# Batched x·yᵀ kernel: raw buffer and semaphore allocation, scheduling context closed after the first loads, hand-written semaphore cleanup at the end

A Trainium2 kernel in Tile, reviewed for correctness before it was run.

## The reference

~~~python
import numpy as np
def setup_inputs():
    batch, n_heads, seq_t, seq_s, channels = 8, 12, 512, 512, 64
    return {
        "x": np.random.randn(batch, n_heads, seq_t, channels).astype(np.float32),
        "y": np.random.randn(batch, n_heads, seq_s, channels).astype(np.float32),
    }
def reference(x: np.ndarray, y: np.ndarray) -> np.ndarray:
    return np.einsum('bhtc,bhsc->bhts', x, y).astype(np.float32)
import numpy as _np_drawn
_drawn = setup_inputs
def setup_inputs():
    _np_drawn.random.seed(105514959)
    return _drawn()
~~~

## The kernel before

This version passed the check below.

~~~python
from contextlib import ExitStack
import concourse.bass as bass
import concourse.tile as tile
from concourse import bass_utils, mybir
from concourse._compat import with_exitstack
@with_exitstack
def kernel_body(
    ctx: ExitStack,
    tc: tile.TileContext,
    x: bass.AP,
    y: bass.AP,
    out: bass.AP,
):
    nc = tc.nc
    B, H, T, C = x.shape
    _, _, S, _ = y.shape
    P = 128
    G = 16
    Q = P // G
    R = T // Q
    NG = B * H // G
    NH = 2 * NG
    V = G // 4
    K = 8
    E = R // K
    D = 32
    SLOTS = 5
    fp32 = mybir.dt.float32
    bf16 = mybir.dt.bfloat16
    u32 = mybir.dt.uint32
    COPY = mybir.ActivationFunctionType.Copy
    assert C == 2 * D and S == T and R == 2 * D and Q * V == D
    xv = x.rearrange("b h t c -> (b h t c)").rearrange("(g p n) -> g p n", p=P, n=R * C)
    yv = y.rearrange("b h t c -> (b h t c)").rearrange("(g p n) -> g p n", p=P, n=R * C)
    ov = out.rearrange("b h t s -> (b h t s)").rearrange(
        "(o u h q n) -> o h q u n", u=2, h=V, q=Q * E, n=K * S
    )
    sb = ctx.enter_context(tc.tile_pool(name="sb", bufs=1))
    ps = ctx.enter_context(tc.tile_pool(name="ps", bufs=1, space=bass.MemoryType.PSUM))
    slots = [sb.tile([P, K * S], fp32, name=f"slot{i}") for i in range(SLOTS)]
    xks = [sb.tile([P, R, C], bf16, name=f"xk{i}") for i in range(NG - 1)]
    ybs = [[sb.tile([P, R // 2 * D], u32, name=f"yb{h}{i}") for i in range(NG - 1 + h)] for h in range(2)]
    xbs = [sb.tile([P, K * E * D], u32, name=f"xb{half}") for half in range(2)]
    xTs = [sb.tile([P, K * D * E], u32, name=f"xT{i}") for i in range(2)]
    yTs = [sb.tile([P, D * R // 2], u32, name=f"yT{i}") for i in range(2)]
    pms = [ps.tile([P, 4, S], fp32, name=f"pm{i}") for i in range(2)]
    engines = {"act": nc.scalar, "dve": nc.vector, "pool": nc.gpsimd, "pe": nc.tensor, "sp": nc.sync}
    sems, ticks, known, snaps, writer, readers = {}, {}, {e: {} for e in engines}, {}, {}, {}
    def need(name, points):
        best = {}
        for p, v in points:
            if known[name].get(p, 0) < v:
                best[p] = max(best.get(p, 0), v)
        for p, v in list(best.items()):
            if any(snaps[q, w].get(p, 0) >= v for q, w in best.items() if q != p):
                del best[p]
        for p, v in best.items():
            engines[name].wait_ge(sems[p], v)
            known[name][p] = v
            for q, w in snaps[p, v].items():
                known[name][q] = max(known[name].get(q, 0), w)
    def emit(name, make, reads=(), writes=(), dma=None):
        points = [writer[r] for r in (*reads, *writes) if r in writer]
        points += [v for w in writes for v in readers.get(w, ())]
        if name == "pool" and name in ticks:
            points.append((name, ticks[name]))
        need(name, points)
        p, step = (name, 1) if dma is None else (f"dma{dma}", 16)
        if p not in sems:
            sems[p] = tc.alloc_semaphore(p)
        make().then_inc(sems[p], step)
        at = (p, ticks.get(p, 0) + step)
        ticks[p] = at[1]
        snaps[at] = {**known[name], p: at[1]}
        if dma is None:
            snaps[at][name] = at[1]
        for r in reads:
            readers.setdefault(r, []).append(at)
        for w in writes:
            writer[w], readers[w] = at, []
    made_slots, loaded, later, late = [], {}, [], (V * NH - V - 1, V * NH - 1)
    in_front = ["dve", "pool", "dve", "act"]
    def copy(name, dst, src, reads, writes):
        emit(
            name,
            lambda: nc.scalar.activation(dst, src, COPY)
            if name == "act"
            else engines[name].tensor_copy(dst, src),
            reads,
            writes,
        )
    def both(i):
        return [("slot", i, 0), ("slot", i, 1)]
    def slot():
        made_slots.append(len(made_slots) % SLOTS)
        return made_slots[-1]
    def load(n):
        i = loaded[n] = slot()
        emit(
            "sp",
            lambda: nc.sync.dma_start(slots[i], (yv if n % 2 else xv)[n // 2]),
            writes=both(i),
            dma=i,
        )
    def compress(n):
        i = loaded.pop(n)
        g = n // 2
        if n % 2 == 0:
            xk = g % (NG - 1)
            dst = xks[xk].rearrange("p r c -> p (r c)")
            copy("act", dst, slots[i], both(i), [("xk", xk)])
            return
        ys = slots[i].rearrange("p (r c) -> p r c", c=C)
        for half in range(2):
            b = g % (NG - 1 + half)
            yv2 = ybs[half][b].bitcast(bf16).rearrange("p (j c w) -> p j w c", j=R // 2, w=2)
            for ch in range(2):
                copy(
                    in_front[2 * half + ch],
                    yv2[ch * 64:(ch + 1) * 64],
                    ys[half * 64:(half + 1) * 64, :, ch * D:(ch + 1) * D].rearrange(
                        "p (j w) c -> p j w c", w=2
                    ),
                    both(i),
                    [("yb", half, b, ch)],
                )
    def mix(i, name, part):
        g, half = divmod(i, 2)
        ch, u = divmod(part, 2)
        lo = half * 64 + u * D
        xk = g % (NG - 1)
        xv2 = xbs[half].bitcast(bf16).rearrange("p (k e c u) -> p k e c u", k=K, e=E, u=2)
        copy(
            name,
            xv2[part * D:(part + 1) * D, :, :, :, u],
            xks[xk][lo:lo + D, :, ch * D:(ch + 1) * D].rearrange("p (e k) c -> p k e c", k=K),
            [("xk", xk)],
            [("xb", half, part)],
        )
    def transposes(i):
        g, half = divmod(i, 2)
        b = g % (NG - 1 + half)
        emit(
            "dve",
            lambda: nc.vector.transpose(
                xTs[half].rearrange("p (k r e) -> p k e r", k=K, e=E),
                xbs[half].rearrange("p (k e c) -> p k e c", k=K, e=E),
            ),
            [("xb", half, part) for part in range(4)],
            [("xT", half)],
        )
        emit(
            "dve",
            lambda: nc.vector.transpose(
                yTs[half].rearrange("p (r j) -> p j r", r=D),
                ybs[half][b].rearrange("p (j c) -> p j c", c=D),
            ),
            [("yb", half, b, ch) for ch in range(2)],
            [("yT", half)],
        )
    def products(o, k):
        i, h = divmod(o, V)
        xT = xTs[i % 2].bitcast(bf16).rearrange("p (k h m) -> p k h m", k=K, h=V)
        yT = yTs[i % 2].bitcast(bf16)
        for j in range(4):
            last = nc.tensor.matmul(
                pms[k // 4][:, j, :], xT[:, k + j, h, :], yT[:, h * S:(h + 1) * S],
                start=True, stop=True,
            )
        return last
    def by_act(o):
        return o % 3 == 2 or o >= V * NH - V
    def store(o, s):
        i, h = divmod(o, V)
        name = "act" if by_act(o) else "sp"
        emit(
            name,
            lambda: engines[name].dma_start(ov[i, h], slots[s]),
            reads=both(s),
            dma=s,
        )
    def result(o, s):
        ot = slots[s].rearrange("p (r s) -> p r s", s=S)
        for k in range(0, K, 4):
            pm = k // 4
            half = o // V % 2
            emit("pe", lambda: products(o, k), [("xT", half), ("yT", half)], [("pm", pm)])
            copy("dve" if o in late else "act", ot[:, k:k + 4, :], pms[pm], [("pm", pm)], [("slot", s, pm)])
            if k == 0:
                while later:
                    store(*later.pop())
        if by_act(o):
            later.append((o, s))
        else:
            store(o, s)
    def prepare(i):
        if i < NH:
            transposes(i)
        if i + 1 < NH:
            for part in range(4):
                mix(i + 1, "dve", part)
    with tc.tile_critical():
        load(0)
        for half, name in enumerate(("dve", "pool")):
            emit(
                name,
                lambda: engines[name].memset(xbs[half], 0.0),
                writes=[("xb", half, part) for part in range(4)],
            )
        need("sp", [("pool", 1)])
        for g in range(1, SLOTS):
            load(g)
        front = []
        for n in range(2 * NG):
            if n == 11:
                result(3, slot())
            compress(n)
            mix(n // 4, "pool", n % 4)
            if n == 4:
                transposes(0)
            if n < 5:
                load(n + SLOTS)
            elif n in (6, 8):
                load(n // 2 + 7)
            elif n < 10:
                front.append(slot())
            if n > 7 and n < 11:
                result(n - 8, front[n - 8])
            if n == 9:
                transposes(1)
        prepare(2)
        for o in range(V, V * NH):
            result(o, slot())
            if o % V == V - 1:
                prepare(o // V + 2)
        store(*later.pop())
        for i, name in enumerate(("dve", "pool", "dve", "pe", "act")):
            need(name, [(f"dma{i}", ticks[f"dma{i}"])])
_INS = ['x', 'y']
_OUTS = [((8, 12, 512, 512), 'float32')]
def kernel(**inputs):
    import numpy as _np
    import concourse.bacc as _bacc
    import concourse.tile as _tile
    from concourse import mybir as _mybir
    from concourse.bass_utils import run_bass_kernel_spmd as _run
    nc = _bacc.Bacc("TRN2", target_bir_lowering=False, num_devices=1)
    arrays, args = {}, []
    for name in _INS:
        a = _np.ascontiguousarray(inputs[name])
        if a.dtype.kind in "iu":
            a = a.astype(_np.int64)
        arrays[f"in_{name}_dram"] = a
        args.append(nc.dram_tensor(f"in_{name}_dram", a.shape, _mybir.dt.from_np(a.dtype), kind="ExternalInput").ap())
    for i, (shape, dtype) in enumerate(_OUTS):
        dt = _mybir.dt.from_np(_np.dtype(dtype))
        args.append(nc.dram_tensor(f"out_{i}_dram", shape, dt, kind="ExternalOutput").ap())
    with _tile.TileContext(nc) as tc:
        kernel_body(tc, *args)
    r = _run(nc, [arrays], core_ids=[0])
    got = tuple(r.results[0][f"out_{i}_dram"] for i in range(len(_OUTS)))
    return got[0]
~~~

## The change

The change takes SBUF, PSUM and semaphores straight from `nc` instead of from pools and `tc.alloc_semaphore`. Only the five first loads stay inside the scheduling context, which is then closed and compiled, so its closing drain and barrier overlap with the loads rather than standing at the end of the kernel. All remaining work is emitted directly, ordered by the kernel's own `emit`/`need` bookkeeping. At the end Pool waits for the final counts and clears the semaphores, all but one of them while the last store is still moving.

~~~diff
--- before.py
+++ after.py
@@ -34,17 +34,17 @@
     yv = y.rearrange("b h t c -> (b h t c)").rearrange("(g p n) -> g p n", p=P, n=R * C)
     ov = out.rearrange("b h t s -> (b h t s)").rearrange(
         "(o u h q n) -> o h q u n", u=2, h=V, q=Q * E, n=K * S
     )
-    sb = ctx.enter_context(tc.tile_pool(name="sb", bufs=1))
-    ps = ctx.enter_context(tc.tile_pool(name="ps", bufs=1, space=bass.MemoryType.PSUM))
-    slots = [sb.tile([P, K * S], fp32, name=f"slot{i}") for i in range(SLOTS)]
-    xks = [sb.tile([P, R, C], bf16, name=f"xk{i}") for i in range(NG - 1)]
-    ybs = [[sb.tile([P, R // 2 * D], u32, name=f"yb{h}{i}") for i in range(NG - 1 + h)] for h in range(2)]
-    xbs = [sb.tile([P, K * E * D], u32, name=f"xb{half}") for half in range(2)]
-    xTs = [sb.tile([P, K * D * E], u32, name=f"xT{i}") for i in range(2)]
-    yTs = [sb.tile([P, D * R // 2], u32, name=f"yT{i}") for i in range(2)]
-    pms = [ps.tile([P, 4, S], fp32, name=f"pm{i}") for i in range(2)]
+    def buffer(name, width, dtype):
+        return nc.alloc_sbuf_tensor(name, [P, width], dtype)[:, :]
+    slots = [buffer(f"slot{i}", K * S, fp32) for i in range(SLOTS)]
+    xks = [buffer(f"xk{i}", R * C, bf16) for i in range(NG - 1)]
+    ybs = [[buffer(f"yb{h}{i}", R // 2 * D, u32) for i in range(NG - 1 + h)] for h in range(2)]
+    xbs = [buffer(f"xb{half}", K * E * D, u32) for half in range(2)]
+    xTs = [buffer(f"xT{i}", K * D * E, u32) for i in range(2)]
+    yTs = [buffer(f"yT{i}", D * R // 2, u32) for i in range(2)]
+    pms = [nc.alloc_psum_tensor(f"pm{i}", [P, 4, S], fp32)[:, :, :] for i in range(2)]
     engines = {"act": nc.scalar, "dve": nc.vector, "pool": nc.gpsimd, "pe": nc.tensor, "sp": nc.sync}
     sems, ticks, known, snaps, writer, readers = {}, {}, {e: {} for e in engines}, {}, {}, {}
     def need(name, points):
         best = {}
@@ -66,9 +66,9 @@
             points.append((name, ticks[name]))
         need(name, points)
         p, step = (name, 1) if dma is None else (f"dma{dma}", 16)
         if p not in sems:
-            sems[p] = tc.alloc_semaphore(p)
+            sems[p] = nc.alloc_semaphore(p)
         make().then_inc(sems[p], step)
         at = (p, ticks.get(p, 0) + step)
         ticks[p] = at[1]
         snaps[at] = {**known[name], p: at[1]}
@@ -106,10 +106,9 @@
         i = loaded.pop(n)
         g = n // 2
         if n % 2 == 0:
             xk = g % (NG - 1)
-            dst = xks[xk].rearrange("p r c -> p (r c)")
-            copy("act", dst, slots[i], both(i), [("xk", xk)])
+            copy("act", xks[xk], slots[i], both(i), [("xk", xk)])
             return
         ys = slots[i].rearrange("p (r c) -> p r c", c=C)
         for half in range(2):
             b = g % (NG - 1 + half)
@@ -132,9 +131,9 @@
         xv2 = xbs[half].bitcast(bf16).rearrange("p (k e c u) -> p k e c u", k=K, e=E, u=2)
         copy(
             name,
             xv2[part * D:(part + 1) * D, :, :, :, u],
-            xks[xk][lo:lo + D, :, ch * D:(ch + 1) * D].rearrange("p (e k) c -> p k e c", k=K),
+            xks[xk].rearrange("p (e k c) -> p k e c", e=E, k=K)[lo:lo + D, :, :, ch * D:(ch + 1) * D],
             [("xk", xk)],
             [("xb", half, part)],
         )
     def transposes(i):
@@ -199,44 +198,49 @@
         if i + 1 < NH:
             for part in range(4):
                 mix(i + 1, "dve", part)
     with tc.tile_critical():
-        load(0)
-        for half, name in enumerate(("dve", "pool")):
-            emit(
-                name,
-                lambda: engines[name].memset(xbs[half], 0.0),
-                writes=[("xb", half, part) for part in range(4)],
-            )
-        need("sp", [("pool", 1)])
-        for g in range(1, SLOTS):
-            load(g)
-        front = []
-        for n in range(2 * NG):
-            if n == 11:
-                result(3, slot())
-            compress(n)
-            mix(n // 4, "pool", n % 4)
-            if n == 4:
-                transposes(0)
-            if n < 5:
-                load(n + SLOTS)
-            elif n in (6, 8):
-                load(n // 2 + 7)
-            elif n < 10:
-                front.append(slot())
-            if n > 7 and n < 11:
-                result(n - 8, front[n - 8])
-            if n == 9:
-                transposes(1)
-        prepare(2)
-        for o in range(V, V * NH):
-            result(o, slot())
-            if o % V == V - 1:
-                prepare(o // V + 2)
-        store(*later.pop())
-        for i, name in enumerate(("dve", "pool", "dve", "pe", "act")):
-            need(name, [(f"dma{i}", ticks[f"dma{i}"])])
+        for n in range(SLOTS):
+            load(n)
+    tc.close()
+    tc.compile()
+    for half, name in enumerate(("dve", "pool")):
+        emit(
+            name,
+            lambda: engines[name].memset(xbs[half], 0.0),
+            writes=[("xb", half, part) for part in range(4)],
+        )
+    front = []
+    for n in range(2 * NG):
+        if n == 11:
+            result(3, slot())
+        compress(n)
+        mix(n // 4, "pool", n % 4)
+        if n == 4:
+            transposes(0)
+        if n < 5:
+            load(n + SLOTS)
+        elif n in (6, 8):
+            load(n // 2 + 7)
+        elif n < 10:
+            front.append(slot())
+        if n > 7 and n < 11:
+            result(n - 8, front[n - 8])
+        if n == 9:
+            transposes(1)
+    prepare(2)
+    for o in range(V, V * NH):
+        result(o, slot())
+        if o % V == V - 1:
+            prepare(o // V + 2)
+    store(*later.pop())
+    last = f"dma{made_slots[-1]}"
+    others = [p for p in sems if p != last]
+    need("pool", [(p, ticks[p]) for p in others])
+    for p in others:
+        nc.gpsimd.sem_clear(sems[p])
+    need("pool", [(last, ticks[last])])
+    nc.gpsimd.sem_clear(sems[last])
 _INS = ['x', 'y']
 _OUTS = [((8, 12, 512, 512), 'float32')]
 def kernel(**inputs):
     import numpy as _np
~~~

## The check

The check is the build for the chip, then a run in the instruction-level simulator with its race detector on. The run must end, and the outputs must be finite and agree with the reference within bounds. The ways it can end:

A. it passes
B. a data race: two accesses to the same memory (SBUF, PSUM or DRAM) that nothing orders, a PSUM bank conflict among them
C. a semaphore race: a wait that different increments can meet, or an increment or clear that is not ordered with a wait and can change what the wait sees
D. deadlock or hang: instructions wait on each other for ever, whether the build finds the cycle, the simulator stops, or the run times out
E. NaN or inf turns up in an output or on the way
F. wrong values: finite, but they differ from the reference by more than the check allows
G. a read of memory that was never written or still holds another tile's data, or an access out of bounds
H. the build refuses the kernel: no space, an operand or instruction that the hardware rules do not allow, or a check of the builder such as low-precision accumulation
I. the chip stops the program with an error

## The review, before the run

**Semaphore cleanup (highest risk).** The old version left cleanup to the context. Now Pool runs `need("pool", [(p, ticks[p]) for p in others])` and clears `others`, and only afterwards waits for `last`. For each clear, every wait on that semaphore must be ordered before it.

Constants: V=4, NG=6, NH=12, so there are 48 results. The slots handed out are 12 loads, 3 in `front`, 1 for result 3 and 44 more, 60 in all. Results 43 to 47 therefore use slots 0 to 4, and `last` is `dma4`.

The final DVE count is 77: 1 memset, 12 compress copies, 24 transposes, 36 mixes and 4 copies for `late` = (43, 47).

Pool's waits after pruning are dma0 to dma3 and `dve` ≥ 77. The snapshot of dve 77 already covers pe, act and pool.

Last waits of each engine:
- PE: its last wait precedes its final tick, which DVE's last copy waits for. Ordered.
- DVE: its last wait precedes tick 77. Ordered.
- SP: its last act is store 43, whose completion is dma0's final count. Ordered.
- ACT: result 47 is copied by DVE, since 47 is in `late`, but is stored by ACT, since `o >= V * NH - V`. The closing `store(*later.pop())` makes ACT execute `wait_ge(dve, 77)` and then start the DMA on dma4.

That ACT wait is followed by nothing that Pool has seen before the first clears. ACT's last compute tick is the second copy of result 46. Store 46, which gives dma3, was issued during `k == 0` of result 47. Both come earlier in ACT's program than the wait.

The only event after the wait is dma4, and `others` excludes dma4. So `nc.gpsimd.sem_clear(sems[p])` for `dve` is unordered with ACT's wait for `dve` ≥ 77. If the clear came first, ACT would wait for ever on zero.

By time the wait probably passes first. Store 46 moves 2 MiB, which outlasts DVE's remaining copy, so an actual stop is unlikely. That is timing rather than order, and a detector that follows waits and clears should report it. Clearing `dve` after the `last` wait would close it.

**Context closing.** `tc.close()` and `tc.compile()` run inside the outer `with`, which exits again later. If the second exit is not idempotent, the build fails. Semaphores allocated after the close may also reuse numbers the context just released; that is safe only if its tail orders its clears before new increments. Neither can be settled from the code.

**Loads across the boundary.** The five loads write distinct slots with distinct semaphores. Later readers still wait through `writer[("slot", i, …)]`. Removing `need("sp", [("pool", 1)])` affects only timing, because no load touches `xbs`.

**Buffer reuse.** `emit` still waits on the last writer and all readers. Each `dmaN` alternates one load or store at a time, as before. Pool still waits on its own tick. No needed ordering among slots, `xb`, `xT`, `yT` or `pm` has changed.

**Space.** Per partition: slots 80 KiB, xk 40, yb 44, xb 16, xT 16, yT 8, total 204 KiB. The Trainium skill's "SBUF — State Buffer" page gives about 208 KiB usable, so it fits. The two PSUM tensors take 8 KiB each, exactly the 16 KiB available.

**PSUM.** Each `pm` covers four whole banks. PE writes it after its reader's tick, and the reader waits for PE. No bank conflict.

**Shapes and numerics.** `xks` is now flat. The view `"p (e k c) -> p k e c"` with slice `[lo:lo + D, :, :, ch * D:…]` names the same elements as the old view. The act copy is 4096 to 4096 elements. The bf16 products and fp32 PSUM are unchanged.

**Uninitialised reads.** Both `xbs` are zeroed before any `mix`, through `("xb", half, part)`.

Least trusted place: the clear of `dve` among `others`, before dma4 is waited for.

A 0.23, B 0.03, C 0.54, D 0.05, E 0.01, F 0.01, G 0.02, H 0.10, I 0.01

Forecast: C

## The result

The version failed with a semaphore race.

~~~text
SemaphoreRace: Pool (I-1134) clears semaphore 105:dve from 77 to 0 and is not ordered after Activation (I-1124)'s wait for it >= 77, which this update can make false again: on hardware the wait may pass before that, after it, or never.
~~~

## The repair

A later version passed the same check. Against the failing version:

~~~diff
--- before.py
+++ after.py
@@ -233,6 +233,7 @@
         if o % V == V - 1:
             prepare(o // V + 2)
     store(*later.pop())
+    emit("act", nc.scalar.nop)
     last = f"dma{made_slots[-1]}"
     others = [p for p in sems if p != last]
     need("pool", [(p, ticks[p]) for p in others])
~~~

## Why

**The fault.** The last result, number 47, is copied by DVE because `late` is `(V * NH - V - 1, V * NH - 1)`, which is (43, 47). It is stored by ACT because `by_act` holds for `o >= V * NH - V`, that is, from 44 on. The closing `store(*later.pop())` therefore makes ACT wait for the writer of both halves of that slot.

The final DVE count is 77: 1 memset, 12 copies in `compress`, 24 transposes, 36 mixes and 4 copies for `late`. The last of them is the second copy of result 47. ACT's wait is thus for `dve` ≥ 77, and no earlier ACT wait can ask for that value. This is the wait the message names.

After it ACT only starts a DMA on `dma4`, the semaphore called `last`. ACT's own tick does not move again. Its final increment comes from the second copy of result 46, and store 46, which raises `dma3`, was issued inside result 47 at `k == 0`. Both stand before the wait in ACT's program.

Pool then runs `need("pool", [(p, ticks[p]) for p in others])`. The list leaves out `dma4`, the only event that follows ACT's wait. Pool learns that `dve` reached 77, but not that ACT has seen it. `nc.gpsimd.sem_clear(sems[p])` then takes `dve` from 77 to 0, which is the update reported. The wait on `last`, which would have supplied the order, comes only after that loop.

In general, `need` proves that the producers' increments have arrived. It does not by itself show that every consumer has passed its wait for the value. A clear needs the second fact as well.

**The repair.** The one added line is `emit("act", nc.scalar.nop)`, placed after the final store. It stands after ACT's wait in ACT's program and raises the `act` semaphore by one, so `ticks["act"]` grows before Pool's `need` reads it. No other snapshot contains this new tick, so pruning cannot drop it and Pool must wait for it. Its own snapshot holds `dve` 77, so the separate wait on `dve` becomes redundant. The chain is now: ACT's wait passes, the nop raises `act`, Pool sees it, Pool clears `dve`.

This is a real ordering and does not merely silence the check. The Trainium skill's "PSUM — Partial Sum Buffer" page warns that an increment on a nop does not show that earlier engine work is complete. That does no harm here. What must lie in the past is a wait, and Pool asks for the total count, which needs every earlier ACT increment too. The store's data is still covered by the wait on `last`.

The repaired version differs by this line alone and passed. The buffers taken from `nc`, the early `tc.close()` and `tc.compile()`, the loads across that boundary and the rewritten `xks` view are therefore not what the checker reported.

Moving the clear of `dve` behind the wait on `last` should also give the order, because the `dma4` transfer is issued only after ACT's wait. This was not run.

The evidence does not show how often, if ever, the clear would come first. The checker reports missing order, not an observed hang.

## On a chip

It could: if Pool's clear came before ACT sampled `dve`, ACT would wait for 77 on a zeroed semaphore, the last store would never start, and Pool would then wait for ever on `last`. The code makes this unlikely, since Pool must first see the 2 MiB store 46 complete on `dma3` while ACT has only DVE's last work to wait for, but that is timing and not order. This rests on the code and the tool's message; no chip run is shown.

## The review in hindsight

The review was right, and its message-level detail holds: it computed the final DVE count as 77, the value the tool prints.

The deciding step was to take each engine in turn and ask whether its last wait precedes something Pool waits for. PE, DVE and SP passed. ACT did not: "The only event after the wait is dma4, and `others` excludes dma4." From there it named the semaphore, the value, the waiter and the clear. It also kept likely timing apart from order, which is why it chose C over D.

Its fix, clearing `dve` after the `last` wait, differs from the repair used but should supply the missing order; it was not run.

It left open whether closing the context early would break the build or reuse semaphore numbers badly. The repaired version keeps that code and passes.

## What to carry to other kernels

When a kernel clears its own semaphores, reaching the final count is not enough: every engine that waits on the semaphore must be shown to have passed its last wait. For each engine, find its last wait and then an event later in that engine's program that the clearing engine waits for. Look hardest at an engine whose last act is to wait and start a DMA, because only that DMA's completion follows the wait. If that completion is deliberately waited for late, another increment placed after the wait in that engine's program, as in the repair, can supply the event. On a nop such an increment does not by itself show that earlier engine work is complete, so check that nothing more than the wait, and what it covers, has to lie in the past.
